# A change to a kernel

A Trainium2 kernel in raw Bass. Each change is traced through the code before it is run; then its result is given, and at the end why.

## The inputs

From the reference program:

~~~python
D_MODEL = 1024
BATCH = 1
SEQ = 512
DEPTH = 2
HEAD_DIM = 64
MIX_WIDTH = D_MODEL
ATT_Q_HEADS = (MIX_WIDTH // 2) // HEAD_DIM
ATT_KV_HEADS = 2
ATT_GROUP = ATT_Q_HEADS // ATT_KV_HEADS
ATT_WIDTH = ATT_Q_HEADS * HEAD_DIM
ATT_KV_WIDTH = ATT_KV_HEADS * HEAD_DIM
WINDOW = 128
BLOCK = 128
RWKV_HEADS = (MIX_WIDTH // 4) // HEAD_DIM
RWKV_WIDTH = RWKV_HEADS * HEAD_DIM
DECAY_LORA = 64
ICLR_LORA = 64
GATE_LORA = 128
RWKV_GN_EPS = 64e-5
CONV_WIDTH = MIX_WIDTH - ATT_WIDTH - RWKV_WIDTH
CONV_K = 3
ATT_PROJ_WIDTH = ATT_WIDTH + 2 * ATT_KV_WIDTH
RWKV_SIZES = (RWKV_WIDTH, RWKV_WIDTH, RWKV_WIDTH, DECAY_LORA, ICLR_LORA, GATE_LORA)
RWKV_PROJ_WIDTH = 3 * RWKV_WIDTH + DECAY_LORA + ICLR_LORA + GATE_LORA
CONV_PROJ_WIDTH = 3 * CONV_WIDTH
PROJ_WIDTH = ATT_PROJ_WIDTH + RWKV_PROJ_WIDTH + CONV_PROJ_WIDTH
D_FF = 2816
N_MOD = 9
EPS = 1e-6
DEPTH_2 = 1
DSA_PATTERNS = ((128, 1), (512, 4), (2048, 16))
DSA_GROUPS = 3
DSA_HEADS = 8
DSA_HEAD_DIM = 64
DSA_BLOCK = 128
def setup_inputs(seed=0):
    out = dict(first_inputs(seed))
    for name, value in second_inputs(seed + 1).items():
        if name != "x":
            out[name + "_2"] = value
    return out
def setup_inputs(seed=0):
    import zlib
    import numpy as np
    out = dict(_drawn_inputs(seed))
    spreads = {}
    factors = {'att_q_gain': 6.126,
     'att_k_gain': 6.606,
     'att_sinks': 3.67,
     'rwkv_w_w2': 8.0,
     'rwkv_a0': 3.192,
     'rwkv_a_w2': 3.246,
     'rwkv_gn_w': 3.021,
     'rwkv_gn_b': 8.0,
     'gdn_norm_w_2': 6.229,
     'w_up_a_2': 2.825}
    for name, (base, spread) in spreads.items():
        noise = np.random.default_rng([zlib.crc32(name.encode()), seed]).standard_normal(out[name].shape)
        drawn = base * np.exp(spread * noise) if base else spread * noise
        out[name] = jnp.asarray(drawn.astype(out[name].dtype))
    for name, factor in factors.items():
        out[name] = (out[name] * factor).astype(out[name].dtype)
    return out
~~~

## The kernel

This version passes the check below. Parts that the changes do not touch are left out, as marked.

~~~python
import math
from contextlib import ExitStack
import concourse.bass as bass
from concourse import mybir
F32 = mybir.dt.float32
F32R = mybir.dt.float32r
ALU = mybir.AluOpType
ACT = mybir.ActivationFunctionType
AX = mybir.AxisListType
P = 128
T = 512
D = 1024
KD = D // P
# ... lines 14 to 16 left out
DEPTH = 2
NMOD = 9
EPS = 1e-6
WIDE = 2 * KD * P
# ... lines 21 to 42 left out
class Unit:
    def __init__(self, group, chunk, out, phase, per, pairs, xy, yf, v1, bt, raw, mb, ub, w, rhs, u, low, up, key_q, read_q, k_tok,
# ... lines 45 to 50 left out
        self.low, self.up, self.more = low, up, more
# ... lines 52 to 68 left out
TT = ARENA // T
HD = 64
NB = T // P
PAIRS = 4
MIX_TILES = 20
DECAY_RATE = math.exp(-0.5)
GN_EPS = 64e-5
LEVELS = 5
# ... lines 77 to 97 left out
OTHERS = (0, 1, 2, 3, 6, 7)
def program(nc, w, out):
    phases = []
    for l in range(LAYERS):
        for f in (2 * l, 2 * l + 1):
            if f % 2:
                phases.append(("mix_in", (l, 0), MIX_TILES // 2, WIDE))
                phases.append(("mix_out", (l, 0), KD // 2, WIDE))
            for half in range(2):
                phases.append(("up", (f, half), HALF, WIDE))
                phases.append(("down", (f, half), KD, TALL))
    phases += [("dsa_in", g, 6, WIDE) for g in range(3)]
    phases += [("gdn_in", 0, 6, WIDE), ("gdn_ba", 0, 1, KD * P), ("dsa_z", 0, 2, WIDE), ("gdn_z", 0, 2, WIDE)]
    phases += [("merge", 0, KD, MERGE), ("merge", 1, KD, MERGE), ("last", 0, 4, WIDE)]
# ... lines 112 to 118 left out
    with ExitStack() as ctx:
        def sb(name, shape, dt=F32):
            return ctx.enter_context(nc.sbuf_tensor(name, shape, dt))
        def sem(name):
# ... lines 123 to 128 stand in the diff
        w_hi = sb("w_hi", [P, 2, WIDE], F32R)
        w_lo = sb("w_lo", [P, 2, WIDE], F32R)
        arena_at = -(-nc.sbuf_base // 32) * 32
# ... lines 132 to 134 left out
        rstd_at = -(-nc.sbuf_base // 32) * 32
        rstd = sb("rstd", [P, T])
        tmp_at = -(-nc.sbuf_base // 32) * 32
        tmp = sb("tmp", [P, 2, T])
# ... lines 139 to 146 left out
        def place(name, shape, dt=F32):
# ... lines 148 to 150 left out
            tensor = nc.alloc_sbuf_tensor_at(name, shape, dt, offset=arena_at + 4 * used[0])
# ... lines 152 to 154 left out
        def tiles(name, first, count, shape=None, dt=F32):
            used[0] = first * T
            assert first + count <= TT, name
            return place(name, shape or [P, count, T], dt)
        used = [0]
        act_hi = place("act_hi", [P, HALF, T], F32R)
        act_lo = place("act_lo", [P, HALF, T], F32R)
        silu = place("silu", [P, 2, T])
        act_f = place("act_f", [P, 2, T])
# ... lines 164 to 167 left out
        proj = tiles("proj", 0, MIX_TILES)
        att_r = tiles("att_r", 20, 5)
        att_s = tiles("att_s", 25, 4, [P, 2, 4, 256])
        att_p = tiles("att_p", 29, 2)
        att_v = tiles("att_v", 31, 1, [P, NB, P])
# ... lines 173 to 178 stand in the diff
        rw_g = tiles("rw_g", 34, 2)
        rw_kk = tiles("rw_kk", 36, 2)
        rw_ls = tiles("rw_ls", 38, 2)
# ... lines 182 to 185 left out
        rw_kr = tiles("rw_kr", 28, 4, [P, 2, 2, T])
        rw_kt = tiles("rw_kt", 40, 2, [P, 2, NB, P])
        rw_bt = tiles("rw_bt", 22, 2, [P, 2, NB, P])
# ... lines 189 to 216 left out
        gd_kq = tiles("gd_kq", 12, 8, [P, 2, PAIRS, T])
        gd_rows = tiles("gd_rows", 32, 3, [P, 3, T])
# ... lines 219 to 242 left out
        spare = [nc.alloc_sbuf_tensor_at(f"spare{s}", [P, WIDE - MERGE], F32, offset=w_hi_at + 4 * (s * WIDE + MERGE)) for s in range(2)]
        def gz(j):
            slot = (start_of["gdn_z", 0] + j // 2) % 2
            return w_raw[:, slot, MERGE:WIDE] if j % 2 == 0 else spare[slot][:]
# ... lines 247 to 282 left out
        ps = ctx.enter_context(nc.psum_tensor("ps", [P, 8, T], F32))
        main = [[ps[:, 2 * s + t] for t in range(2)] for s in range(2)]
        rwu = [Unit(group=l * NB // 2, chunk=2 * l * NB, out=l * NB, phase=l, per=4, pairs=2, xy=d_xy, yf=d_yf, v1=d_v1, bt=d_bt,
# ... lines 286 to 306 left out
        att_out_hi = sem("att_out_hi")
# ... lines 308 to 320 left out
        conv_hi = sem("conv_hi")
        conv_ready = sem("conv_ready")
# ... lines 323 to 340 left out
        mix_pool_own = sem("mix_pool_own")
        mixed_ready = sem("mixed_ready")
        others_lo = sem("others_lo")
        rw_out = sem("rw_out")
        rw_out_hi = sem("rw_out_hi")
        rw_tokens_a = sem("rw_tokens_a")
        rw_tokens_b = sem("rw_tokens_b")
        rw_turned = sem("rw_turned")
# ... lines 349 to 352 left out
        delta_ub = sem("delta_ub")
# ... lines 354 to 356 left out
        delta_o_ready = sem("delta_o_ready")
# ... lines 358 to 421 left out
        c_row_ready = sem("c_row_ready")
        raw_loaded = [sem("raw_loaded0"), sem("raw_loaded1")]
        w_hi_ready = sem("w_hi_ready")
        w_lo_ready = sem("w_lo_ready")
# ... lines 426 to 463 left out
        def masks4(which, n=4):
# ... lines 465 to 482 left out
        def _(sp):
# ... lines 484 to 487 left out
            for q in range(ADA_FIRST):
                if q == ADA_FIRST - 2:
                    sp.dma_start(w_raw[:, 0, 0:WIDE], w["up"]((0, 0), 0)).then_inc(raw_loaded[0], 16)
# ... lines 491 to 496 left out
            for (kind, at, n, size), p0 in zip(phases, starts):
# ... lines 498 to 500 left out
                def load(i, odd):
                    slot = (p0 + odd) % 2
# ... lines 503 to 512 left out
                    if not (isinstance(i, int) and p0 + i < 2):
                        sp.wait_ge(w_lo_ready, p0 + i - 1)
                    sp.dma_start(w_raw[:, slot, 0:size], w[kind](at, i)).then_inc(raw_loaded[slot], 16)
# ... lines 516 to 528 left out
        def _(pool):
# ... lines 530 to 588 left out
            def mix_pool(pool, l):
# ... lines 590 to 598 left out
                for j in range(2):
                    pool.wait_ge(act_evac, p0 + 8 + j)
                    pool.wait_ge(dve_evac, p0 + 8 + j)
                    u, y = proj[:, 14 + 2 * j], proj[:, 15 + 2 * j]
                    own(pool.tensor_tensor(u, u, y, ALU.mult))
                    own(pool.tensor_scalar(y, u, vcol(l, "conv", 4 + j), None, ALU.mult))
                    for back in (1, 2):
                        own(pool.tensor_scalar(conv_t[:, 0], u, vcol(l, "conv", 2 * (2 - back) + j), None, ALU.mult))
# ... lines 607 to 617 stand in the diff
            pool.memset(ones[:], 1.0).then_inc(const_ready, 1)
            pool.memset(eps[:], EPS).then_inc(const_ready, 1)
            def second_pool(pool):
                p0 = start_of["dsa_in", 0]
# ... lines 622 to 634 left out
                sub = T // DILATION[2]
# ... lines 636 to 672 left out
        def dve_ada_piece(dve, ws, piece):
            for t in range(2):
                col = 2 * piece + t
                last = dve.tensor_tensor_reduce(ws[:, t], ws[:, t], c_row[:], 1.0, b_ada[:, col:col + 1], ALU.mult, ALU.add,
                                                mod[:, col:col + 1])
# ... lines 678 to 727 left out
        def norm_act_out(act, n, shift):
            for j in range(KD):
                act.wait_ge(hn_tmp, n * KD + j + 1)
                if shift is None:
                    act.activation(hn_hi[:, j], tmp[:, j % 2], ACT.Copy).then_inc(hn_hi_ready, 1)
                else:
                    act.activation(hn_hi[:, j], tmp[:, j % 2], ACT.Identity, bias=shift[:, j:j + 1]).then_inc(hn_hi_ready, 1)
# ... lines 735 to 737 left out
        def norm_dve(dve, own, n, gain, scale, shift, rstd_done=False):
# ... lines 739 to 744 left out
            def low(j):
                dve.wait_ge(hn_hi_ready, n * KD + j + 1)
                if shift is None:
                    dve.tensor_tensor(hn_lo[:, j], tmp[:, j % 2], hn_hi[:, j].bitcast(F32), ALU.subtract).then_inc(hn_ready, 1)
                else:
                    dve.scalar_tensor_tensor(hn_lo[:, j], tmp[:, j % 2], shift[:, j:j + 1], hn_hi[:, j].bitcast(F32),
                                             ALU.add, ALU.subtract).then_inc(hn_ready, 1)
# ... lines 752 to 760 left out
        def split_act(act, piece, size):
            if size is None:
                return
            slot = piece[1]
            act.wait_ge(raw_loaded[slot], 8 * piece[0] + (16 if slot == 0 else 8))
            if not (isinstance(piece[0], int) and piece[0] < 2):
                act.wait_ge(piece_done, piece[0] - 1)
            act.activation(w_hi[:, slot, 0:size], w_raw[:, slot, 0:size], ACT.Copy).then_inc(w_hi_ready, 1)
        def split_dve(dve, piece, size):
            if size is None:
                return
            slot = piece[1]
            dve.wait_ge(w_hi_ready, piece[0] + 1)
            dve.tensor_tensor(w_lo[:, slot, 0:size], w_raw[:, slot, 0:size], w_hi[:, slot, 0:size].bitcast(F32),
                              ALU.subtract).then_inc(w_lo_ready, 1)
        def ahead(p0, n, size, i, odd):
            piece = p0 + i + 1
            slot = (p0 + odd + 1) % 2
# ... lines 779 to 785 stand in the diff
                pe.wait_ge(dve_evac, p - 1)
            def products(t, k):
# ... lines 788 to 794 stand in the diff
                return pe.matmul(bank, wl, x_hi[:, k], start=False, stop=(k == K - 1))
            if by_k:
                for k in range(K):
                    for t in range(tiles):
                        last = products(t, k)
            else:
                for t in range(tiles):
                    for k in range(K):
                        last = products(t, k)
            last.then_inc(piece_done, 1)
        def after_ffn(f):
            return 3 * (f // 2) + (1 if f % 2 == 0 else 3)
        def ffn_pe(pe, f):
            l = f // 2
            n = 3 * l + 2 * (f % 2)
            for half in range(2):
                p0 = start_of["up", (f, half)]
                def up(i, odd):
                    def ready(k):
                        if isinstance(i, int) and i == 0 and half == 0:
                            pe.wait_ge(hn_ready, n * KD + k + 1)
                    pe_piece(pe, p0 + i, (p0 + odd) % 2, KD, 2, hn_hi, hn_lo, ready,
                             by_k=isinstance(i, int) and i == 0 and half == 0)
                steps(pe, HALF, up)
                p1 = start_of["down", (f, half)]
                def down(i, odd):
                    def ready(k):
                        if k == 0:
                            pe.wait_ge(dve_evac, p1 - 1)
                        if k == HALF - 1:
                            pe.wait_ge(dve_evac, p1)
                    pe_piece(pe, p1 + i, (p1 + odd) % 2, HALF, 1, act_hi, act_lo, ready)
# ... lines 827 to 832 left out
        def ffn_act(act, f):
# ... lines 834 to 839 left out
            for half in range(2):
                p0 = start_of["up", (f, half)]
                a0 = (2 * f + half) * HALF
                def up(i, odd):
                    s = (p0 + odd) % 2
                    split_act(act, *ahead(p0, HALF, WIDE, i, odd))
                    if f == 1 and half == 0 and isinstance(i, int) and i == 0:
                        act.wait_ge(c_row_loaded, 32)
                        act.activation(c_row[:], c_row[:], ACT.Silu).then_inc(c_row_ready, 1)
# ... lines 849 to 853 left out
                    act.activation(act_hi[:, bass.ds(i, 1), :], act_f[:, s:s + 1], ACT.Copy).then_inc(act_hi_ready, 1)
                steps(act, HALF, up)
                p1 = start_of["down", (f, half)]
                def down(i, odd):
                    s = (p1 + odd) % 2
                    split_act(act, *ahead(p1, KD, TALL, i, odd))
                    if half and i == 0:
                        act.activation(warm[:], eps[:], ACT.Sqrt)
                    if half and i:
                        act.wait_ge(dve_evac, p1 + i)
                        norm_square(act, after_ffn(f), i - 1)
                    act.wait_ge(piece_done, p1 + i + 1)
                    act.wait_ge(dve_evac, p1 + i - 1)
                    act.activation(act_f[:, s], main[s][0], ACT.Copy).then_inc(act_evac, 1)
                if half == 0:
                    steps(act, KD, down)
                else:
                    for i in range(KD):
                        down(i, i % 2)
                    act.wait_ge(dve_evac, p1 + KD)
                    norm_square(act, after_ffn(f), KD - 1)
        def ffn_dve(dve, own, f):
            l = f // 2
            mi = 0 if f % 2 == 0 else 6
            norm_dve(dve, own, 3 * l + 2 * (f % 2), gains[:, l, 2 * (f % 2)], mods(l, mi + 1), mods(l, mi), rstd_done=f == 0)
            for half in range(2):
# ... lines 880 to 891 stand in the diff
                        dve.wait_ge(dve_evac, p0 + i - 1)
                    dve.tensor_tensor(act_f[:, s], silu[:, s], main[s][1], ALU.mult).then_inc(act_f_ready, 1)
                    dve.wait_ge(act_f_ready, a0 + i + 1)
                    dve.wait_ge(act_hi_ready, a0 + i + 1)
                    dve.tensor_tensor(act_lo[:, bass.ds(i, 1), :], act_f[:, s:s + 1],
                                      act_hi[:, bass.ds(i, 1), :].bitcast(F32), ALU.subtract).then_inc(dve_evac, 1)
                if n_ada:
                    for i in range(HALF):
                        up(i, i % 2, i < n_ada)
                else:
                    steps(dve, HALF, lambda i, odd: up(i, odd, False))
# ... lines 903 to 906 left out
                p1 = start_of["down", (f, half)]
                d0, d_ada = ADA_SLOTS.get((f, half, "down"), (0, 0))
                def down(i, odd):
                    s = (p1 + odd) % 2
                    split_dve(dve, *ahead(p1, KD, TALL, i, odd))
# ... lines 912 to 915 left out
                    dve.wait_ge(act_evac, p1 + i + 1)
# ... lines 917 to 926 left out
        def att_scores_pe(pe, l, u):
# ... lines 928 to 931 left out
            for j in range(2):
                for g in range(2):
                    last = pe.matmul(ps[:, 2 + g, j * 256:j * 256 + wide], proj[half(g), 2 * pair + j, n * P:(n + 1) * P],
                                     proj[half(g), 4, (n + 1) * P - wide:(n + 1) * P], start=True, stop=True)
# ... lines 936 to 958 left out
        def att_guests_pe(pe, l, at):
# ... lines 960 to 970 left out
            if at == ATT_SLOT:
# ... lines 972 to 974 left out
                for n in range(NB):
                    for j in range(4):
                        col = 8 * n + 2 * j
# ... lines 978 to 1001 left out
            if at == 18:
# ... lines 1003 to 1006 left out
                last.then_inc(rw_turned, 1)
        def head_sums_pe(pe, bank, squares):
            heads = blk[:].rearrange("p (c i) -> p c i", c=2)[:, :, 0]
            for j in range(2):
                for n in range(NB):
                    col = 8 * j + 2 * n
# ... lines 1013 to 1039 left out
        def narrow_pe(pe, p, ready=None, tiles=2, by_k=False, guests=None):
            slot = p % 2
            pe.wait_ge(w_lo_ready, p + 1)
# ... lines 1043 to 1047 left out
            def products(t, k):
                col = (k * tiles + t) * P
                wh, wl = w_hi[:, slot, col:col + P], w_lo[:, slot, col:col + P]
# ... lines 1051 to 1076 left out
        def project_pe(pe, kind, at, n, first_wait=None, tiles=2, by_k=False):
            p0 = start_of[kind, at]
            def piece(i, odd):
                def ready(k):
# ... lines 1081 to 1092 left out
        def project_act(act, kind, at, n, size, dest, group=None):
            p0 = start_of[kind, at]
            def piece(i, odd):
# ... lines 1096 to 1098 left out
                act.activation(unshuffle(dest[:, bass.ds(2 * i, 1), :], group), in_order(main[s][0], group), ACT.Copy).then_inc(act_evac, 1)
# ... lines 1100 to 1203 left out
        def dsa_turned_act(act, a, u):
# ... lines 1205 to 1208 left out
            act.activation(ds_p[:, 0:nk], ps[:, 4:4 + nk], ACT.Copy).then_inc(att_p_ready, 1)
        def dsa_out_act(act, a, u):
            n, pair, U = u // 2, u % 2, A0 + 8 * a + u
            act.wait_ge(att_pv, U + 1)
            act.activation(ds_q[a][:, 2 * pair:2 * pair + 2, n * P:(n + 1) * P], ps[:, 6, 0:256].rearrange("p (j t) -> p j t", j=2),
                           ACT.Copy).then_inc(att_out, 1)
        def dsa_v_act(act, f, m):
            R = 12 * f + m
            act.wait_ge(dsa_rotated, R + 1)
            act.activation(ds_v[f % 2][:, m - 8].rearrange("p n t -> p (n t)"), ps[:, 7], ACT.Copy).then_inc(dsa_turn_read, 1)
# ... lines 1219 to 1245 left out
        def second_pe(pe):
            nn = 3 * LAYERS * KD
            for f in range(4):
                p0 = start_of["dsa_in", f] if f < 3 else start_of["gdn_in", 0]
                for i in range(6):
                    first = f == 0 and i == 0
                    narrow_pe(pe, p0 + i, (lambda k: pe.wait_ge(hn_ready, nn + k + 1)) if first else None, by_k=first,
# ... lines 1253 to 1302 left out
            pe.wait_ge(delta_o_ready, OUTS)
            pe.wait_ge(delta_state, STATES)
            def merge(i, odd, p0, y_hi, y_lo, y_ready=None):
                p, slot = p0 + i, (p0 + odd) % 2
                pe.wait_ge(w_lo_ready, p + 1)
                pe.wait_ge(act_evac, p - 1)
                pe.wait_ge(dve_evac, p - 1)
                for k in range(KD + 4):
                    x_hi, x_lo, t = (hn_hi, hn_lo, 0) if k < KD else (y_hi, y_lo, 1)
# ... lines 1312 to 1314 left out
                    wh, wl = w_hi[:, slot, k * P:(k + 1) * P], w_lo[:, slot, k * P:(k + 1) * P]
# ... lines 1316 to 1334 left out
            for i in range(3):
                pe_piece(pe, p0 + i, (p0 + i) % 2, KD, 2, mg_hi, mg_lo, lambda k: None if i else pe.wait_ge(merged, k + 1), by_k=i == 0)
            p, slot = p0 + 3, (p0 + 3) % 2
            pe.wait_ge(w_lo_ready, p + 1)
            pe.wait_ge(act_evac, p - 1)
            pe.wait_ge(dve_evac, p - 1)
            for t in range(2):
                for k in range(KD):
                    col = (2 * k + t) * P
                    wh, wl = w_hi[:, slot, col:col + P], w_lo[:, slot, col:col + P]
# ... lines 1345 to 1355 left out
        def second_act(act):
# ... lines 1357 to 1434 left out
            act.activation(gd_neglog[:].rearrange("p n h -> p (n h)"), ps[:, 0, 0:8 * NB], ACT.Copy, scale=-1.0).then_inc(gd_log_ready, 1)
            act.wait_ge(gd_turned, 1)
            act.activation(gd_vt[:].rearrange("p a b c -> p a (b c)"), ps[:, 4:8], ACT.Copy).then_inc(gd_tokens_a, 1)
            gd_delta_act(act)
            act.wait_ge(delta_state, STATES)
            act.wait_ge(delta_o_ready, OUTS)
            act.activation(gd_kq[:, 0], gd_y[:], ACT.Square).then_inc(gd_y_squared, 1)
            act.activation(ya_hi[:], ds_q[0][:], ACT.Copy).then_inc(ya_high, 1)
            for part in range(2):
                p0 = start_of["merge", part]
                def piece(i, odd):
# ... lines 1446 to 1450 left out
                    if part == 0 and 2 <= i < 6:
                        act.wait_ge(gd_y_ready, i - 1)
                        act.activation(yb_hi[:, i - 2], gd_y[:, i - 2], ACT.Copy).then_inc(yb_high, 1)
                    if part and i:
                        act.wait_ge(dve_evac, p0 + i)
                        act.activation(mg_hi[:, i - 1], mg[:, i - 1], ACT.Copy).then_inc(merged_hi, 1)
# ... lines 1457 to 1462 left out
            act.activation(mg_hi[:, KD - 1], mg[:, KD - 1], ACT.Copy).then_inc(merged_hi, 1)
            p0 = start_of["last", 0]
            def piece(i, odd):
# ... lines 1466 to 1478 left out
                act.activation(tmp[:, s], main[s][0], ACT.Copy).then_inc(act_evac, 1)
# ... lines 1480 to 1520 left out
        def second_dve(dve, own):
# ... lines 1522 to 1576 left out
            dve.tensor_tensor(mx, mx, r[:, 3:4].broadcast_to([8, 3, T]), ALU.mult).then_inc(dsa_weights, 1)
# ... lines 1578 to 1606 left out
            dve.tensor_tensor(ends, gd_ends[:].unsqueeze(2).broadcast_to([P, 32, HD]), ends, ALU.subtract).then_inc(gd_to_end, 1)
# ... lines 1608 to 1617 left out
            dve.wait_ge(delta_o_ready, OUTS)
            dve.wait_ge(delta_state, STATES)
            dve.wait_ge(ya_high, 1)
            dve.tensor_tensor(ya_lo[:], ds_q[0][:], ya_hi[:].bitcast(F32), ALU.subtract).then_inc(ya_ready, 1)
            for part in range(2):
# ... lines 1623 to 1625 left out
                def piece(i, odd):
# ... lines 1627 to 1637 left out
                    if part == 0 and 3 <= i < 7:
                        dve.wait_ge(yb_high, i - 2)
                        dve.tensor_tensor(yb_lo[:, i - 3], gd_y[:, i - 3], yb_hi[:, i - 3].bitcast(F32), ALU.subtract).then_inc(yb_ready, 1)
# ... lines 1641 to 1650 left out
                def merged_low(j):
                    dve.wait_ge(merged_hi, j + 1)
                    dve.tensor_tensor(mg_lo[:, j], mg[:, j], mg_hi[:, j].bitcast(F32), ALU.subtract).then_inc(merged, 1)
# ... lines 1654 to 1657 left out
            def piece(i, odd):
                s = (p0 + odd) % 2
                split_dve(dve, *ahead(p0, 4, WIDE, i, odd))
# ... lines 1661 to 1686 left out
        def mix_pe(pe, l):
            v = l + 1
            p0 = start_of["mix_in", (l, 0)]
            for i in range(MIX_TILES // 2):
                narrow_pe(pe, p0 + i, (lambda k: pe.wait_ge(hn_ready, (3 * l + 1) * KD + k + 1)) if i == 0 else None, by_k=i == 0,
# ... lines 1692 to 1703 left out
            last.then_inc(rw_turned, 1)
# ... lines 1705 to 1709 left out
            last.then_inc(rw_turned, 1)
            pe.wait_ge(factors_ready, 2 * v)
            pe.wait_ge(rw_tokens_a, v)
            pe.wait_ge(rw_tokens_b, v)
            rw_delta_pe(pe, rwu[l])
            p1 = start_of["mix_out", (l, 0)]
            def out_products(i, ks, ts=(0, 1)):
                slot = (p1 + i) % 2
                for t in ts:
                    bank = main[slot][t]
                    for k in ks:
                        col = (2 * k + t) * P
                        wh, wl = w_hi[:, slot, col:col + P], w_lo[:, slot, col:col + P]
                        pe.matmul(bank, wh, hn_hi[:, k], start=(k == 0), stop=False)
                        pe.matmul(bank, wh, hn_lo[:, k], start=False, stop=False)
                        last = pe.matmul(bank, wl, hn_hi[:, k], start=False, stop=(k == RECURRENT[-1]))
                return last
            pe.wait_ge(delta_o_ready, NB * v)
            pe.wait_ge(delta_state, (2 * NB + 1) * v)
            for j in range(2):
# ... lines 1730 to 1736 stand in the diff
            out_products(0, OTHERS[0:2], (1,))
            pe.wait_ge(gn_rooted, v)
            for j in range(2):
                last = head_spread_pe(pe, 6 + j, j)
            last.then_inc(gn_spread, 1)
            out_products(0, OTHERS[2:], (1,))
            pe.wait_ge(w_lo_ready, p1 + 2)
            out_products(1, OTHERS)
            pe.wait_ge(mixed_ready, v)
# ... lines 1746 to 1752 stand in the diff
        def mats_pe(pe, d, s):
            G = d.group + s
            pe.wait_ge(delta_xy_ready, 4 * LEVELS * G)
            if d.more:
                pe.wait_ge(delta_w1_ready, G)
            for a in range(2):
# ... lines 1759 to 1764 left out
                def up(hp, j, c):
                    tok = slice(n * P + HD * c, n * P + HD * c + HD)
                    at = 256 * j + HD
                    return pe.matmul(ps[half(c), level_bank(2 * a + hp), at:at + 2 * HD], d.up[0][half(hp), j0 + j, tok],
                                     d.up[1][half(hp), :, j0 + j, tok], start=True, stop=True)
# ... lines 1770 to 1775 left out
                if d.more:
                    for j, c in jc:
                        read_more(pe, d, s, a, 0, j, c)
                        up(1, j, c)
                    for j, c in jc:
                        up(0, j, c)
# ... lines 1782 to 1787 left out
                else:
                    for j, c in jc:
                        for hp in range(2):
                            up(hp, j, c)
# ... lines 1792 to 1807 left out
        def level_v_pe(pe, d, s, m):
            G = d.group + s
            i = LEVELS * G + m
# ... lines 1811 to 1821 left out
        def level_x_pe(pe, d, s, m):
            i = LEVELS * (d.group + s) + m
# ... lines 1824 to 1835 left out
        def level_act(act, d, s, m):
            i = LEVELS * (d.group + s) + m
            for q in range(4):
                act.wait_ge(delta_v1_summed, 4 * i + q + 1)
                act.activation(d.v1[:, q].rearrange("p j t -> p (j t)"), ps[:, level_bank(q), 0:P], ACT.Copy).then_inc(delta_v1_ready, 1)
        def level_dve(dve, d, s, m):
            G = d.group + s
            i = LEVELS * G + m
            for q in range(4):
                dve.wait_ge(delta_xy_summed, 4 * i + q + 1)
                sums = ps[:, level_bank(q), P:3 * P]
                if m < LEVELS - 1:
                    xy = d.xy[:, q].rearrange("p j w t -> p (j w t)")
                    dve.tensor_tensor(xy, xy, sums, ALU.subtract).then_inc(delta_xy_ready, 1)
                else:
                    dve.tensor_tensor(d.yf[:, G % d.yf.shape[1], q], d.xy[:, q, :, 1],
                                      sums.rearrange("p (j w t) -> p j w t", w=2, t=HD)[:, :, 1], ALU.subtract).then_inc(delta_xy_ready, 1)
# ... lines 1853 to 1888 left out
        def read_pe(pe, d, s, i):
# ... lines 1890 to 1898 left out
            if c == 0:
                pe.wait_ge(delta_o_ready, d.out + n)
# ... lines 1901 to 1940 left out
        def rhs_dve(dve, own, d, s, i):
# ... lines 1942 to 1947 left out
            dve.tensor_tensor(d.rhs[half(c)], d.w(half(c), G % 2, n), q, ALU.subtract).then_inc(delta_rhs_ready, 1)
# ... lines 1949 to 1957 left out
        def u_act(act, d, s, i):
# ... lines 1959 to 1963 left out
            act.activation(dst, src, ACT.Copy).then_inc(delta_u_ready, 1)
        def out_act(act, d, s, i):
            n, c = d.place(s, i)
            if c:
                act.wait_ge(delta_o_summed, d.chunk + d.per * s + i + 1)
                act.activation(d.y[:, :, n * P:(n + 1) * P], ps[:, O_BANK, 0:d.pairs * P].rearrange("p (j t) -> p j t", t=P),
                               ACT.Copy).then_inc(delta_o_ready, 1)
        def rw_delta_pe(pe, d):
            mats_pe(pe, d, 0)
            for m in range(LEVELS):
# ... lines 1974 to 2008 left out
        def rw_delta_act(act, d):
            for m in range(LEVELS):
# ... lines 2011 to 2022 left out
            u_act(act, d, 0, 3)
            level_act(act, d, 1, 4)
            out_act(act, d, 0, 3)
# ... lines 2026 to 2037 stand in the diff
            rw_mc1_dve(dve, d, 1)
# ... lines 2039 to 2046 stand in the diff
            level_dve(dve, d, 1, 3)
            state_dve(dve, d, 0, 3)
            level_dve(dve, d, 1, 4)
            for i in range(4):
                rhs_dve(dve, own, d, 1, i)
                state_dve(dve, d, 1, i)
# ... lines 2053 to 2093 left out
        def gd_delta_pe(pe):
# ... lines 2095 to 2097 left out
            for m in range(LEVELS):
# ... lines 2099 to 2168 left out
        def mix_act(act, l):
# ... lines 2170 to 2183 left out
            def turned(u):
# ... lines 2185 to 2188 left out
                act.activation(att_p[:, 0:nk], ps[:, 4:4 + nk], ACT.Copy).then_inc(att_p_ready, 1)
            def out(u):
                n, pair, U = u // 2, u % 2, 8 * l + u
                act.wait_ge(att_pv, U + 1)
                act.activation(proj[:, 2 * pair:2 * pair + 2, n * P:(n + 1) * P], ps[:, 6, 0:256].rearrange("p (j t) -> p j t", j=2),
                               ACT.Copy).then_inc(att_out, 1)
            for at in range(MIX_TILES):
# ... lines 2196 to 2198 left out
                if at % 2:
                    m = MIX_ORDER[2 * i]
                    first_evac_act(act, p0 + i, proj[:, m:m + 1])
                else:
                    split_act(act, *whole(p0 + i + 1))
                if at == 1:
                    act.wait_ge(act_evac, p0 + 1)
                    act.activation(att_r[:, 4], proj[:, 4], ACT.Square).then_inc(qk_squared, 1)
# ... lines 2207 to 2209 left out
                if at == 4:
                    act.wait_ge(att_v_turned, v)
                    act.activation(att_v[:].rearrange("p a b -> p (a b)"), ps[:, 6], ACT.Copy).then_inc(att_v_ready, 1)
                if at in (5, 7):
# ... lines 2214 to 2216 left out
                    act.activation(att_r[:, j:j + 2], proj[:, j:j + 2], ACT.Square).then_inc(qk_squared, 1)
# ... lines 2218 to 2225 left out
                if at == 13:
                    act.wait_ge(shifted, 4 * l + 2)
                    for j in range(2):
                        last = act.activation(rw_bonus[:, j], proj[:, 8 + j], ACT.Square, scale=vcol(l, "k_k", j))
                    last.then_inc(kk_squared, 1)
                if at == 16:
                    act.wait_ge(shifted, 4 * v)
                    act.activation(proj[0:HD, 12], proj[0:HD, 12], ACT.Tanh)
                    act.activation(proj[:, 13], proj[:, 13], ACT.Sigmoid).then_inc(lora_ready, 1)
# ... lines 2235 to 2253 left out
                if at == 19:
                    act.wait_ge(lora_out, 3 * l + 3)
                    act.activation(rw_g[:], ps[:, 2:4], ACT.Copy).then_inc(gates_ready, 1)
# ... lines 2257 to 2268 stand in the diff
            split_act(act, (p1 + 1, (p1 + 1) % 2), WIDE)
            act.wait_ge(gn_centred, v)
            act.activation(rw_r[:], rw_y[:], ACT.Square).then_inc(gn_squared, 1)
            act.wait_ge(gn_square_sums, v)
            act.activation(head_roots[:].rearrange("p j n h -> p (j n h)"), ps[:, 6, 0:4 * NB], ACT.Sqrt, bias=gn_eps[:],
                           scale=1.0 / HD).then_inc(gn_roots, 1)
            act.wait_ge(rw_out, v)
            act.activation(hn_hi[:, 4:6], rw_y[:], ACT.Copy).then_inc(rw_out_hi, 1)
# ... lines 2277 to 2283 stand in the diff
                    act.wait_ge(dve_evac, p1 + i)
                    norm_square(act, 3 * l + 2, 2 * i - 2)
                    norm_square(act, 3 * l + 2, 2 * i - 1)
                act.wait_ge(piece_done, p1 + i + 1)
                if isinstance(i, int) and i < 2:
                    act.wait_ge(mixed_ready, v)
                else:
                    act.wait_ge(dve_evac, p1 + i - 1)
                act.activation(tmp[:, s], main[s][0], ACT.Copy).then_inc(act_evac, 1)
            for i in range(KD // 2):
                out_piece(i, i % 2)
            act.wait_ge(dve_evac, p1 + KD // 2)
            norm_square(act, 3 * l + 2, KD - 2)
            norm_square(act, 3 * l + 2, KD - 1)
        def mix_dve(dve, own, l):
# ... lines 2299 to 2334 left out
            def evac(i):
                m = MIX_ORDER[2 * i + 1]
                second_evac_dve(dve, p0 + i, proj[:, m:m + 1])
            def shifts(i):
                x = proj[:, 2 * i:2 * i + 2]
                dve.wait_ge(act_evac, p0 + i + 1)
                dve.wait_ge(dve_evac, p0 + i + 1)
                dve.tensor_tensor(shift[:, :, 1:T], x[:, :, 0:T - 1], x[:, :, 1:T], ALU.subtract)
# ... lines 2343 to 2347 left out
            r, k, val = proj[:, 6:8], proj[:, 8:10], proj[:, 10:12]
            for at in range(MIX_TILES):
# ... lines 2350 to 2355 left out
                if at % 2 == 0:
                    if i:
                        evac(i - 1)
                    split_dve(dve, *whole(p0 + i + 1))
                if at == 4:
                    dve.wait_ge(qk_roots, 2 * l + 1)
                    own(dve.reciprocal(att_r[:, 4], att_r[:, 4]))
                    dve.scalar_tensor_tensor(proj[:, 4], proj[:, 4], qk_gain[:], att_r[:, 4], ALU.mult, ALU.mult).then_inc(k_normed, 1)
# ... lines 2364 to 2377 left out
                if at == 17:
# ... lines 2379 to 2381 left out
                    own(dve.tensor_tensor(rw_sw[:], rw_ls[:], rw_sw[:], ALU.subtract))
                    ls = rw_ls[:].rearrange("p j (c i) -> p (j c) i", i=HD)
                    dve.tensor_tensor(rw_ed[:].rearrange("p j (c i) -> p (j c) i", i=HD), ls[:, :, HD - 1:HD].broadcast_to([P, 16, HD]),
                                      ls, ALU.subtract).then_inc(logs_ready, 1)
# ... lines 2386 to 2403 left out
            dve.wait_ge(bonus_sums, v)
            dve.tensor_tensor(rw_bonus[:], ps[:, 6:8], val, ALU.mult).then_inc(factors_ready, 1)
            dve.wait_ge(rw_turned, 3 * v)
            dve.tensor_copy(rw_kt[:].rearrange("p a b c -> p a (b c)"), ps[:, 0:2]).then_inc(rw_tokens_b, 1)
# ... lines 2408 to 2415 stand in the diff
            split_dve(dve, (p1 + 1, (p1 + 1) % 2), WIDE)
            dve.wait_ge(gn_roots, v)
            dve.reciprocal(head_roots[:], head_roots[:]).then_inc(gn_rooted, 1)
            dve.wait_ge(gn_spread, v)
# ... lines 2420 to 2424 left out
            dve.wait_ge(rw_out, v)
            dve.wait_ge(rw_out_hi, v)
            dve.tensor_tensor(hn_lo[:, 4:6], rw_y[:], hn_hi[:, 4:6].bitcast(F32), ALU.subtract).then_inc(mixed_ready, 1)
# ... lines 2428 to 2434 stand in the diff
                    norm_add(dve, 3 * l + 2, 2 * i - 2)
                if i:
                    norm_add(dve, 3 * l + 2, 2 * i - 1)
                dve.wait_ge(act_evac, p1 + i + 1)
# ... lines 2439 to 2458 left out
        def _(act):
            act.wait_ge(c_row_loaded, 16)
            act.activation(c_row[:], c_row[:], ACT.Silu).then_inc(c_row_ready, 1)
# ... lines 2462 to 2464 left out
            split_act(act, (0, 0), WIDE)
            for l in range(LAYERS):
                act.wait_ge(dve_evac, start_of["up", (2 * l, 0)])
                ffn_act(act, 2 * l)
                mix_act(act, l)
                act.wait_ge(dve_evac, start_of["up", (2 * l + 1, 0)])
# ... lines 2471 to 2473 left out
        def _(dve):
            own = Chain(dve, dve_own)
            dve.wait_ge(small_loaded, 32)
            dve.wait_ge(c_row_ready, 1)
            for q in range(ADA_FIRST):
                if q == ADA_FIRST - 3:
                    norm_dve_rstd(dve, own, 0)
                if q == ADA_FIRST - 1:
                    split_dve(dve, (0, 0), WIDE)
# ... lines 2483 to 2503 left out
def host_vec(g):
    import numpy as np
    col = lambda v, n: v.reshape(DEPTH, n, P).transpose(2, 0, 1)
    parts = {
        "mu": col(g["rwkv_mu"], 8), "w0": col(g["rwkv_w0"], 2), "a0": col(g["rwkv_a0"], 2),
# ... lines 2509 to 2518 left out
def host_vec2(g):
    import numpy as np
    col = lambda v, n: v.reshape(n, P).T
# ... lines 2522 to 2552 left out
def kernel(**inputs):
# ... lines 2554 to 2559 left out
    def up(wt):
# ... lines 2561 to 2600 left out
~~~

## The check

Each version is built for the chip and then run in the instruction-level simulator with its race detector on. The run must end, and the outputs must be finite and agree with the reference within bounds. A version can fail by a data race, a semaphore race, a deadlock, NaN or inf, wrong values, a read of memory that it has not written, or a refusal by the build. The simulator fills memory that was never written with NaN and refuses most reads of bytes that still belong to an earlier tile.

## Change 1, to the kernel above

~~~diff
--- before.py
+++ after.py
@@ -123,6 +123,7 @@
             return ctx.enter_context(nc.semaphore(name))
         h = sb("h", [P, KD, T])
         hn_hi = sb("hn_hi", [P, KD, T], F32R)
+        hn_lo_at = -(-nc.sbuf_base // 32) * 32
         hn_lo = sb("hn_lo", [P, KD, T], F32R)
         w_raw = sb("w_raw", [P, 2, WIDE])
         w_hi_at = -(-nc.sbuf_base // 32) * 32
@@ -173,6 +174,9 @@
         shift = tiles("shift", 32, 2)
         conv_t = tiles("conv_t", 42, 1)
         conv_y = proj[:, 14:18].rearrange("p (j x) t -> p j x t", x=2)[:, :, 1]
+        conv_own = nc.alloc_sbuf_tensor_at("conv_own", [P, 2, T], F32, offset=hn_lo_at + 4 * 6 * T)
+        out3_hi = tiles("out3_hi", 6, 4, [P, WIDE], F32R)
+        out3_lo = tiles("out3_lo", 10, 4, [P, WIDE], F32R)
         rw_sw = tiles("rw_sw", 20, 2)
         rw_a = tiles("rw_a", 22, 2)
         rw_r = tiles("rw_r", 32, 2)
@@ -607,11 +611,7 @@
                         own(pool.tensor_tensor(y[:, back:T], y[:, back:T], conv_t[:, 0, 0:T - back], ALU.add))
                 pool.wait_ge(act_evac, p0 + 10)
                 pool.wait_ge(dve_evac, p0 + 10)
-                pool.tensor_tensor(conv_y, conv_y, proj[:, 18:20], ALU.mult).then_inc(conv_ready, 1)
-                pool.wait_ge(conv_hi, l + 1)
-                pool.tensor_tensor(hn_lo[:, 6:8], conv_y, hn_hi[:, 6:8].bitcast(F32), ALU.subtract).then_inc(others_lo, 1)
-                pool.wait_ge(att_out_hi, l + 1)
-                pool.tensor_tensor(hn_lo[:, 0:4], proj[:, 0:4], hn_hi[:, 0:4].bitcast(F32), ALU.subtract).then_inc(others_lo, 1)
+                pool.tensor_tensor(conv_own[:], conv_y, proj[:, 18:20], ALU.mult).then_inc(conv_ready, 1)
                 assert n[0] == POOL_MIX, n
                 for s in range(NB // 2):
                     delta_pool(pool, rwu[l], s)
@@ -779,7 +779,8 @@
             if isinstance(i, int):
                 return (piece, slot), size_of(piece)
             return (piece, slot), size
-        def pe_piece(pe, p, slot, K, tiles, x_hi, x_lo, ready, by_k=False):
+        def pe_piece(pe, p, slot, K, tiles, x_hi, x_lo, ready, by_k=False, weights=None):
+            w_his, w_los = weights or (w_hi[:, slot], w_lo[:, slot])
             pe.wait_ge(w_lo_ready, p + 1)
             if not (isinstance(p, int) and p < 2):
                 pe.wait_ge(act_evac, p - 1)
@@ -788,7 +789,7 @@
                 if t == 0:
                     ready(k)
                 col = (k * tiles + t) * P
-                wh, wl = w_hi[:, slot, col:col + P], w_lo[:, slot, col:col + P]
+                wh, wl = w_his[:, col:col + P], w_los[:, col:col + P]
                 bank = main[slot][t]
                 pe.matmul(bank, wh, x_hi[:, k], start=(k == 0), stop=False)
                 pe.matmul(bank, wh, x_lo[:, k], start=False, stop=False)
@@ -880,12 +881,12 @@
                 p0 = start_of["up", (f, half)]
                 a0 = (2 * f + half) * HALF
                 n0, n_ada = ADA_SLOTS.get((f, half, "up"), (0, 0))
-                if f == 1 and half == 0:
-                    dve.wait_ge(c_row_ready, 2)
                 def up(i, odd, with_ada, p0=p0, a0=a0, n0=n0):
                     s = (p0 + odd) % 2
                     split_dve(dve, *ahead(p0, HALF, WIDE, i, odd))
                     if with_ada:
+                        if p0 == start_of["up", (1, 0)] and i == 0:
+                            dve.wait_ge(c_row_ready, 2)
                         dve_ada(dve, n0 + i)
                     dve.wait_ge(act_evac, p0 + i + 1)
                     if not (p0 == 0 and isinstance(i, int) and i < 2):
@@ -1730,7 +1731,7 @@
                 last = pe.matmul(ps[:, 4 + j], blk[:], rw_y[:, j], start=True, stop=True)
             last.then_inc(gn_sums, 1)
             pe.wait_ge(w_lo_ready, p1 + 1)
-            pe.wait_ge(others_lo, 2 * v)
+            pe.wait_ge(others_lo, len(OTHERS) * v)
             out_products(0, OTHERS, (0,))
             pe.wait_ge(gn_squared, v)
             head_sums_pe(pe, 6, rw_r).then_inc(gn_square_sums, 1)
@@ -1746,7 +1747,8 @@
             for i in range(2):
                 out_products(i, RECURRENT).then_inc(piece_done, 1)
             def out_piece(i, odd):
-                pe_piece(pe, p1 + i, (p1 + odd) % 2, KD, 2, hn_hi, hn_lo, lambda k: None)
+                pe_piece(pe, p1 + i, (p1 + odd) % 2, KD, 2, hn_hi, hn_lo, lambda k: None,
+                         weights=(out3_hi[:], out3_lo[:]) if i == 2 else None)
             for i in range(2, KD // 2):
                 out_piece(i, i % 2)
             norm_sums(pe, 3 * l + 2)
@@ -2026,12 +2028,22 @@
             for i in range(4):
                 u_act(act, d, 1, i)
                 out_act(act, d, 1, i)
-        def rw_delta_dve(dve, own, d):
+        def others_low(dve, l, j):
+            if j < 4:
+                dve.wait_ge(att_out_hi, l + 1)
+                x = proj[:, j]
+            else:
+                dve.wait_ge(conv_hi, l + 1)
+                x = conv_own[:, j - 6]
+            dve.tensor_tensor(hn_lo[:, j], x, hn_hi[:, j].bitcast(F32), ALU.subtract).then_inc(others_lo, 1)
+        def rw_delta_dve(dve, own, d, l):
             rw_masks_dve(dve, d, 0)
             for m in range(LEVELS):
                 if m == 0:
                     rw_mc1_dve(dve, d, 0)
                 level_dve(dve, d, 0, m)
+                if m < LEVELS - 1:
+                    others_low(dve, l, OTHERS[m])
             rhs_dve(dve, own, d, 0, 0)
             rw_masks_dve(dve, d, 1)
             state_dve(dve, d, 0, 0)
@@ -2039,8 +2051,10 @@
             rhs_dve(dve, own, d, 0, 1)
             level_dve(dve, d, 1, 0)
             state_dve(dve, d, 0, 1)
+            others_low(dve, l, OTHERS[4])
             level_dve(dve, d, 1, 1)
             rhs_dve(dve, own, d, 0, 2)
+            others_low(dve, l, OTHERS[5])
             level_dve(dve, d, 1, 2)
             state_dve(dve, d, 0, 2)
             rhs_dve(dve, own, d, 0, 3)
@@ -2257,12 +2271,12 @@
                     act.wait_ge(rw_turned, 3 * l + 1)
                     act.activation(rw_vt[:].rearrange("p a b c -> p a (b c)"), ps[:, 4:6], ACT.Copy)
             act.wait_ge(piece_done, p_end)
+            act.wait_ge(rw_turned, 3 * l + 2)
+            act.activation(rw_bt[:].rearrange("p a b c -> p a (b c)"), ps[:, 2:4], ACT.Copy).then_inc(rw_tokens_a, 1)
             act.wait_ge(att_out, 8 * v)
             act.activation(hn_hi[:, 0:4], proj[:, 0:4], ACT.Copy).then_inc(att_out_hi, 1)
             act.wait_ge(conv_ready, v)
-            act.activation(hn_hi[:, 6:8], conv_y, ACT.Copy).then_inc(conv_hi, 1)
-            act.wait_ge(rw_turned, 3 * l + 2)
-            act.activation(rw_bt[:].rearrange("p a b c -> p a (b c)"), ps[:, 2:4], ACT.Copy).then_inc(rw_tokens_a, 1)
+            act.activation(hn_hi[:, 6:8], conv_own[:], ACT.Copy).then_inc(conv_hi, 1)
             rw_delta_act(act, rwu[l])
             act.activation(warm[:], eps[:], ACT.Sqrt)
             p1 = start_of["mix_out", (l, 0)]
@@ -2277,7 +2291,9 @@
             def out_piece(i, odd):
                 s = (p1 + odd) % 2
                 if i == 0:
-                    split_act(act, (p1 + 2, p1 % 2), WIDE)
+                    act.wait_ge(raw_loaded[p1 % 2], 8 * (p1 + 2) + (16 if p1 % 2 == 0 else 8))
+                    act.wait_ge(delta_o_ready, NB * v)
+                    act.activation(out3_hi[:], w_raw[:, p1 % 2], ACT.Copy).then_inc(w_hi_ready, 1)
                 elif i > 1:
                     split_act(act, *ahead(p1, KD // 2, WIDE, i, odd))
                 if i:
@@ -2408,8 +2424,8 @@
             dve.wait_ge(rw_tokens_a, v)
             own(dve.memset(state_p[:], 0.0))
             dve.memset(state[:], 0.0).then_inc(delta_state, 1)
-            dve.wait_ge(others_lo, 2 * l + 1)
-            rw_delta_dve(dve, own, rwu[l])
+            dve.wait_ge(conv_ready, v)
+            rw_delta_dve(dve, own, rwu[l], l)
             dve.wait_ge(gn_sums, v)
             dve.scalar_tensor_tensor(rw_y[:], ps[:, 4:6], -1.0 / HD, rw_y[:], ALU.mult, ALU.add).then_inc(gn_centred, 1)
             p1 = start_of["mix_out", (l, 0)]
@@ -2428,7 +2444,8 @@
             def out_piece(i, odd):
                 s = (p1 + odd) % 2
                 if i == 0:
-                    split_dve(dve, (p1 + 2, p1 % 2), WIDE)
+                    dve.wait_ge(w_hi_ready, p1 + 3)
+                    dve.tensor_tensor(out3_lo[:], w_raw[:, p1 % 2], out3_hi[:].bitcast(F32), ALU.subtract).then_inc(w_lo_ready, 1)
                 elif i != 1:
                     split_dve(dve, *ahead(p1, KD // 2, WIDE, i, odd))
                 if i > 1:
~~~

### Trace

1. Hunks in order.
 - `hn_lo_at` records the address of `hn_lo`.
 - `conv_own` covers `hn_lo[:, 6:8]`. `out3_hi` takes arena tiles 6–9 and `out3_lo` takes 10–13.
 - Pool writes its last conv product to `conv_own` and loses two subtractions with the waits on `conv_hi` and `att_out_hi`.
 - `pe_piece` gains `weights`.
 - The wait `c_row_ready >= 2` moves into `up`.
 - PE waits for `others_lo` at 6v instead of 2v; `out_piece` 2 uses `out3_*`.
 - DVE gains `others_low`, called six times within the delta.
 - ACT copies `rw_bt` earlier and reads `conv_own`.
 - ACT and DVE split mix_out piece p1+2 into `out3_*`.
 - DVE waits for `conv_ready` instead of `others_lo >= 2l+1`.

2. Shapes and addresses. WIDE = 2·8·128 = 2048 words, which is four tiles of 512, so `out3_hi` ends at tile 9 and `out3_lo` at tile 13. `conv_own` starts 6·T words into `hn_lo` and holds 2·T words, exactly columns 6 and 7. The base expression has the same form as the one for `w_hi_at`, from which the `spare` overlays are placed. No new space is taken. A 128-column slice of `[P, WIDE]` gives PE the same F32R operand as before, and `weights or (...)` leaves other callers on their slot.

3. Does Pool overwrite `hn_lo[:, 6:8]` while PE still reads the normed input? mix_in has ten pieces, p0..p0+9. Pool waits for `act_evac` and `dve_evac` at p0+10, so both banks of the last piece have been evacuated. The second bank's sum ends with k = 7, and the Trainium skill's TensorE page says matmuls start and complete in program order. Evacuation of the finished sum therefore follows every read of `hn_lo`. The body of `second_evac_dve` is left out, but a bank evacuated before its sum ended would already be wrong. The `dve_evac` wait closes this.

4. Chain on `conv_own`: Pool increments `conv_ready`; ACT waits for v, copies to `hn_hi[:, 6:8]` and increments `conv_hi`; DVE waits for l+1 and subtracts into `hn_lo[:, j]`. For j = 6 the source `conv_own[:, 0]` and the destination are the same bytes, with the same step and no shift. Port 1 overtaking port 0 matters for partial overlap in 2-port modes; this is `tensor_tensor`, which has no 2-port mode, on an exact overlap. ACT's read comes before DVE's overwrite through `conv_hi`. All operands are SBUF and start at partition 0.

5. Count of `others_lo`. LEVELS = 5, so m = 0..3 gives columns 0, 1, 2, 3; `OTHERS[4]` = 6 and `OTHERS[5]` = 7. That is six increments per layer, all by DVE. PE waits for 6v: 6 in the first layer, 12 in the second. Each needed column is covered once; columns 4 and 5 come through `mixed_ready`.

6. Can the new DVE waits form a cycle? ACT now does the `rw_bt` copy first, on `rw_turned >= 3l+2`, then `att_out_hi`, then waits for `conv_ready`, then `conv_hi`, then enters the delta. DVE waits for `rw_tokens_a`, `conv_ready`, then inside the delta for `att_out_hi`. Pool reaches `conv_ready` from evacuations that precede all this, with no wait on ACT's copies any more. PE's turns are printed only in part; nothing shown makes them wait for `att_out_hi` or `conv_hi`. By the time DVE asks for column 6, ACT's `conv_hi` is already ahead of its own delta work. No cycle is visible.

7. Removed guard on DVE. The old `others_lo >= 2l+1` meant that Pool had finished reading `conv_y` for the subtraction. Now the only late reader of `conv_y` and tiles 18–19 is the product carrying `conv_ready`, and ACT reads `conv_own`. Delta buffers placed over tiles 14–19 are thus protected by `conv_ready`. Tiles 0–3 are read by DVE later than Pool did; DVE's opening delta writes (`rw_masks_dve`) were not ordered after that Pool read before, so they should not lie there. Pool's `delta_pool` writes formerly followed it; their addresses are left out.

8. Earlier `rw_bt` copy: tiles 22–23 also hold `rw_a`. The wait for the turn remains, and only the conv and attention waits move behind it. A Pool reader of `rw_a` would have to be in the unprinted lines before conv; none is shown.

9. The split for p1+2. ACT waits for `raw_loaded` at 8(p1+2)+16 or +8, the formula of `split_act`, with the same parity. The dropped wait `piece_done >= p1+1` guarded `w_hi` of that slot, which is no longer written here. `w_hi_ready` reaches p1+3, DVE waits for p1+3, and `w_lo_ready` reaches p1+3, which PE's `w_lo_ready, p + 1` needs at p = p1+2. SP reloads the raw slot for p1+4 only at `w_lo_ready >= p1+3`, after both reads.
 At i = 2, `ahead` gives p1+3 in the other slot with `piece_done >= p1+2`. At i = 3 it gives p1+4 in slot p1%2 with `piece_done >= p1+3`, after both p1 and p1+2. All hold.

10. Are tiles 6–13 free when `out3_*` is written? They held r, k, val and the lora rows. PE passes `delta_o_ready` NB·v and the final `delta_state` before the group-norm sums; ACT then passes `gn_centred`, `gn_square_sums` and `rw_out` before `out_piece(0)`. Delta reads by PE and its producers are behind that chain, and DVE's `out3_lo` follows through `w_hi_ready`.
 One question stays: DVE reads `rw_y` for `hn_lo[:, 4:6]` after `rw_out_hi`, while ACT goes straight on to `out3_hi` without `mixed_ready`. That races only if `rw_y` lies in tiles 6–9. Its declaration is left out, so no finding follows.

11. The next writers of these tiles are `act_hi` and `act_lo` of the following FFN (tiles 0–10 and 11–21). ACT writes after `piece_done` of a later piece and DVE after `act_hi_ready`, so PE's reads of `out3_*` have ended.

12. The `c_row_ready >= 2` wait now needs `with_ada` at i = 0 of `("up", (1, 0))`. The `ADA_SLOTS` table is left out. If that slot has entries, the wait precedes the first `dve_ada` read there; earlier splits do not touch `c_row`. ACT's increment comes after its own split and depends on no DVE work behind this wait.

13. Weighing. Counts, slots and waits agree in every printed place. The riskiest new access is the `out3_hi` write over tiles 6–9, closed for delta readers by the `rw_out` and `delta_o_ready` waits. The residual danger is a race with a buffer whose place is unprinted, `rw_y` first. The forecast is a pass.

Verdict before the run: it passes the check (chance of passing: 77 in 100).

### Result

The version passed the check. It also gave the right result on a Trainium2 chip.

## Why change 1 passed

A near version failed with a data race:

~~~text
RaceCondition: Single-core race (core 0)
WRITE(d_raw_86) without proper synchronization with prior op READ(proj_56) which is Pool instruction #108, but this WRITE is only synchronized with Pool instructions through #65.
Prior Instruction I-1243 :  PL TensorScalarPtr wait:S[mix_pool_own]>=4 out=[dt.float32@conv_t_62_set:[[512, 128], [1, 512]]] in=[dt.float32@proj_56_set+7168:[[10240, 128], [1, 512]], dt.float32@vec_set+22:[[60, 128], [1, 1]]] op0=AluOpType.mult reverse0=False op1=AluOpType.bypass reverse1=False apply_transpose=False is_tensor_scalar_addr=False is_scalar_tensor_tensor=False is_tensor_tensor_scan=False negate_second_output=False  update:S[mix_pool_own]++1
[cut]
~~~

From that version to this one:

~~~diff
--- before.py
+++ after.py
@@ -2425,4 +2425,5 @@
             own(dve.memset(state_p[:], 0.0))
             dve.memset(state[:], 0.0).then_inc(delta_state, 1)
+            dve.wait_ge(conv_ready, v)
             rw_delta_dve(dve, own, rwu[l], l)
             dve.wait_ge(gn_sums, v)
~~~

The change could most easily have broken at the entry to DVE's delta. The kernel before it had two guards there. DVE waited for `others_lo` at `2 * l + 1`, which Pool raised after `conv_ready`. ACT also waited for `conv_ready` before the `rw_bt` copy that raises `rw_tokens_a`, and DVE waits for that. The change takes away the first and moves the `rw_bt` copy ahead of the conv wait, so `rw_tokens_a` no longer says that Pool's convolution is done. The line that keeps it right is `dve.wait_ge(conv_ready, v)` before `rw_delta_dve`.

The near version differs only by lacking that line. Its message names a write to `d_raw` against Pool's read of `proj` at element 7168, which is tile 14 (14 · 512): `u` of `j = 0`, read by the product into `conv_t[:, 0]`. The write was ordered only through Pool instruction #65, the read is #108. The message does not name the writer's engine; DVE's delta is likely, since the DVE wait alone removes the race. That `d_raw` overlaps tile 14 comes from the message; its placement is not printed.

The rule comes from the code and message: a buffer reused by another engine than its last reader must be ordered after that reader's completion, here by DVE's wait on `conv_ready`. `conv_ready` rides on the product that ends Pool's conv chain.

The trace in hindsight. The forecast was right. Step 7 decided it: it saw that `others_lo` guarded the old tiles and that delta buffers over tiles 14–19 are "protected by `conv_ready`". It missed that the moved `rw_bt` copy also took away a second order through `rw_tokens_a`; step 8 looked only at `rw_a`. Step 13 ranked the `out3_hi` write as riskiest, while the only race a run shows is at `d_raw` without the DVE wait. Steps 6, 7, 8, 10, 11 and 12 rest partly on left-out lines: PE's turns, the delta buffers' places, readers of `rw_a`, `rw_y`'s place, ACT's `piece_done` wait in the FFN and `ADA_SLOTS`. For this version the pass settles the doubts about `rw_y` and `delta_pool` in the simulator; on the chip, the result was right.

To carry over. When a subtraction moves to another engine and its semaphore wait goes with it, list what that wait and any reordered increment also guarded, such as buffers laid over the old operands, and look for the wait on the last reader that replaces them.
